# A change to a kernel

A Trainium2 kernel in Tile. Each change is traced through the code before it is run; then its result is given, and at the end why.

## The inputs

From the reference program:

~~~python
D_MODEL = 1024
BATCH = 1
SEQ = 256
DEPTH = 2
HEAD_DIM = 64
N_HEADS = D_MODEL // HEAD_DIM
ATTN_WIDTH = N_HEADS * HEAD_DIM
ATTN_SCALE = HEAD_DIM ** -0.5
N_MIXERS = 4
Q_BLOCK = 128
ROW_CHUNK = 128
REL_BUCKETS = 32
REL_MAX_DIST = 2048
DILATED_PAIRS = ((128, 1), (512, 4), (2048, 16))
SB_CLIP = 60.0
NSA_KV_HEADS = 4
NSA_GROUP = N_HEADS // NSA_KV_HEADS
NSA_KV_WIDTH = NSA_KV_HEADS * HEAD_DIM
NSA_CMP_LEN = 32
NSA_CMP_STRIDE = 16
NSA_CMP_HIDDEN = 256
NSA_SEL_BLOCK = 64
NSA_TOP_N = 16
NSA_WINDOW = 512
MOBA_BLOCK = 256
MOBA_TOP_K = 3
N_EXPERTS = 16
N_GROUPS = 4
EXPERTS_PER_GROUP = N_EXPERTS // N_GROUPS
MOE_TOP_K = 2
D_EXPERT = 256
MOE_BLOCK = 256
DEEPNORM_ALPHA = (2 * DEPTH) ** 0.25
DEEPNORM_BETA = (8 * DEPTH) ** -0.25
LN_EPS = 1e-5
NEG_INF = -1e30
FORCED_SCORE = 1e9
GROUP_HEADS = 4
GROUP_WIDTH = D_MODEL // N_GROUPS
HEAD_DIM_2 = GROUP_WIDTH // GROUP_HEADS
MIX_WIDTH = N_GROUPS * GROUP_WIDTH
CONV_WIDTH = 3
RWKV_DECAY_RANK = 64
RET_CHUNK = 128
def setup_inputs(seed=0):
    out = dict(first_inputs(seed))
    for name, value in second_inputs(seed + 1).items():
        if name != "x":
            out[name + "_2"] = value
    return out
def setup_inputs(seed=0):
    import zlib
    import numpy as np
    out = dict(_drawn_inputs(seed))
    spreads = {}
    factors = {'ffn1_norm_2': 3.624,
     'rwkv_w2_f_2': 8.0,
     'rwkv_w2_b_2': 8.0,
     'rwkv_a0_f_2': 4.785,
     'rwkv_a0_b_2': 4.973,
     'rwkv_a2_f_2': 4.368,
     'rwkv_a2_b_2': 4.38,
     'rwkv_k_k_2': 21.942,
     'rwkv_k_a_2': 5.891,
     'rwkv_lnx_g_2': 8.0,
     'rwkv_lnx_b_2': 30.454,
     'ret_gn_g_2': 7.527,
     'mla_q_a_norm_2': 8.0,
     'mla_kv_a_norm_2': 8.0,
     'ffn2_norm_2': 5.382,
     'final_norm_2': 8.29}
    for name, (base, spread) in spreads.items():
        noise = np.random.default_rng([zlib.crc32(name.encode()), seed]).standard_normal(out[name].shape)
        drawn = base * np.exp(spread * noise) if base else spread * noise
        out[name] = jnp.asarray(drawn.astype(out[name].dtype))
    for name, factor in factors.items():
        out[name] = (out[name] * factor).astype(out[name].dtype)
    return out
~~~

## The kernel

This version passes the check below. Parts that the changes do not touch are left out, as marked.

~~~python
import numpy as np
from contextlib import ExitStack
import concourse.bass as bass
import concourse.tile as tile
from concourse import mybir
F32 = mybir.dt.float32
F32R = mybir.dt.float32r
I32 = mybir.dt.int32
AF = mybir.ActivationFunctionType
OP = mybir.AluOpType
AX = mybir.AxisListType
T, D = 256, 1024
ALPHA = float(4 ** 0.25)
LN_EPS = 1e-5
NORM_EPS = 1e-6
GN_EPS = 64e-5
NEG = -1.0e30
SDEC = -float(np.exp(-0.5))
def col_tiles(w, n):
    f = w.shape[1]
    return np.ascontiguousarray(w.reshape(8, 128, f // n, n).transpose(2, 1, 0, 3))
def row_tiles(w, r):
    k, f = w.shape
    return np.ascontiguousarray(w.reshape(k // (128 * r), r, 128, f).transpose(0, 2, 1, 3)).reshape(-1, 128, r * f)
def consts():
# ... lines 26 to 34 left out
    def dil(d):
        return [np.where((d >= 0) & (d <= 128), 0, NEG), np.where((d >= 0) & (d % 4 == 0), 0, NEG),
                np.where((d >= 0) & (d % 16 == 0), 0, NEG)]
    m1 = np.concatenate(dil(d1[::-1]) + dil(d0[::-1]), axis=1).astype(f)
    sb = np.concatenate([d1 > 0, d0 > 0], axis=1)
    wt = np.broadcast_to(np.tile(np.array([4, 3, 2, 1], f), 2), (128, 8))
    rk = np.broadcast_to(np.tile(np.array([3, 2, 1, 0], f), 8), (128, 32))
# ... lines 42 to 51 left out
    hs = np.stack([p < 64, p >= 64], axis=1)
    def rot(n):
        r, h = np.zeros((128, 128), f), n // 2
        for o in range(0, 128, n):
            for k in range(h):
                r[o + h + k, o + k] = -1
                r[o + k, o + h + k] = 1
        return r
# ... lines 60 to 71 left out
def pack(I):
    g = lambda k: np.asarray(I[k])
    P = {}
# ... lines 75 to 139 left out
TURNS = "2131011110111101102111121111311110110011121112110111111111121"
RAW2 = 8
class Net:
    halves = (slice(0, 512), slice(512, 1024))
    def __init__(self, ctx, tc, A):
        self.tc, self.nc, self.A = tc, tc.nc, A
        self.ctx = ctx
        self.nraw = 4
        self.npt = 6
        self.grain = 512
        pool = lambda n, **k: ctx.enter_context(tc.tile_pool(name=n, **k))
        self.cp = pool("cp", bufs=1)
        self.wp = pool("wp", bufs=4)
        self.xp = pool("xp", bufs=2)
        self.rest = None
        self.ps = pool("ps", bufs=2, space=bass.MemoryType.PSUM)
        self.mh = self.cp.tile([128, 8], F32, name="mh")
        self.nc.vector.memset(self.mh, -0.5)
    def psum(self, n):
        self.wide = n
        return self.tc.tile_pool(name="pa", bufs=1, space=bass.MemoryType.PSUM)
    def psA(self):
        return self.pa.tile([128, self.wide], F32, name="psA", bufs=2048 // self.wide)
    def acc(self):
        return [[self.psA() for _ in range(2)] for _ in range(2)]
    def psB(self):
        return self.ps.tile([128, 512], F32, name="psB", bufs=2)
    def psC(self):
        return self.ps.tile([128, 512], F32, name="psC", bufs=2)
    def bcast(self, pool, ap, n, eng=None, **k):
        t = pool.tile([128, n], F32, **k) if pool is not None else self.row()
        (eng or self.nc.scalar).dma_start(out=t, in_=bass.AP(tensor=ap.tensor, offset=ap.offset, ap=[[0, 128], [1, n]]))
        return t
    def fetch(self, ap, piece=1024, ring=None, cut=1024):
        out = []
        for c in range(0, ap.shape[-1], piece):
            n = min(piece, ap.shape[-1] - c)
            raw = ring() if ring else self.wp.tile([128, 1024], F32, name="raw", bufs=self.nraw)
            for o in range(0, n, cut):
                m = min(n, o + cut)
                self.nc.sync.dma_start(out=raw[:, o:m], in_=ap[:, c + o:c + m])
            out.append((raw, n))
        return out
    def parts(self, raws, pool=(), ring=None, grain=None):
        grain = grain or self.grain
        for i, (raw, n) in enumerate(raws):
            hi, lo = ring() if ring else (self.wp.tile([128, 1024], F32R, name="w" + q, bufs=5) for q in ("hi", "lo"))
            for o in range(0, n, grain):
                r = slice(o, min(n, o + grain))
                self.split(hi[:, r], lo[:, r], raw[:, r], i in pool)
            yield hi, lo
    def wload(self, ap, piece=1024):
        n = ap.shape[-1]
        return [next(self.parts(self.fetch(ap[:, c:min(n, c + piece)], piece))) for c in range(0, n, piece)]
    def split(self, hi, lo, src, pool=False):
        self.hi = self.nc.scalar.activation(hi, src, AF.Copy)
        return (self.nc.gpsimd if pool else self.nc.vector).tensor_tensor(out=lo, in0=src, in1=hi.bitcast(F32), op=OP.subtract)
    def mm3(self, out, a, b, start, stop):
        mm = self.nc.tensor.matmul
        mm(out, a[0], b[0], start=start, stop=False)
        mm(out, a[0], b[1], start=False, stop=False)
        mm(out, a[1], b[0], start=False, stop=stop)
    def mm(self, out, a, b, start=True, stop=True):
        return self.nc.tensor.matmul(out, a, b, start=start, stop=stop)
    def proj_b(self, out, w, c0, n, x, ks=range(8)):
        for k in ks:
            s = slice(c0 + k * n, c0 + (k + 1) * n)
            self.mm3(out, (w[0][:, s], w[1][:, s]), (x[0][:, k, :], x[1][:, k, :]), k == 0, k == 7)
    def to_T(self, src, dst, kb, c, n, rev=False):
        nc = self.nc
        for h in range(0, n, 4):
            m = min(4, n - h)
            t = self.psC().rearrange("p (k c) -> p k c", c=128)
            for k in range(m):
                nc.tensor.transpose(t[:, k, :], src[:, (h + k) * 128:(h + k + 1) * 128], self.ident)
            a = dst[0][:, kb + h:kb + h + m, c * 128:(c + 1) * 128]
            b = dst[1][:, kb + h:kb + h + m, c * 128:(c + 1) * 128]
            if rev:
                a, b = a[:, :, ::-1], b[:, :, ::-1]
            self.split(a, b, t[:, :m, :])
    def new_T(self, tag="xT"):
        return tuple(self.sp.tile([128, 8, 256], F32R, name=tag + s, bufs=1) for s in "hl")
    def row(self):
        return self.xp.tile([128, D], F32, name="row", bufs=4)
    def rstd(self, ss, out, scale, eps, n=1):
        nc = self.nc
        nc.vector.tensor_scalar(ss, ss, scale, eps, op0=OP.mult, op1=OP.add)
        nc.gpsimd.tensor_tensor(out=out, in0=ss, in1=self.mh[:, :n], op=OP.pow)
    def rms(self, x, i, dst=None):
# ... lines 229 to 231 left out
        for c in range(2):
# ... lines 233 to 235 left out
            ss = self.xp.tile([128, 4], F32, name="ss", bufs=4)
# ... lines 237 to 246 left out
    def sum(self, out, x, scale, acc, f, c, s):
        a = acc[c][s.start // 512]
        a, b = (x[c][:, s], a) if f == "x" else (a, x[c][:, s])
        return self.nc.vector.scalar_tensor_tensor(out=out[c][:, s], in0=a, scalar=scale, in1=b, op0=OP.mult, op1=OP.add)
    def finish(self):
        if self.rest:
            self.rest()
            self.rest = None
    def new_x(self):
        return [self.xp.tile([128, D], F32, name="x", bufs=4) for _ in range(2)]
    def swiglu(self, x, n, l, ni):
        nc = self.nc
        with self.tc.tile_pool(name="ffn", bufs=1) as sp:
# ... lines 260 to 262 left out
            acc = self.acc()
            def down(f, h, w, c, halves=self.halves):
                cs = slice(c * 128, c * 128 + 128)
                for s in halves:
                    self.mm3(acc[c][s.start // 512], (h[0][:, cs], h[1][:, cs]), (w[0][:, s], w[1][:, s]), f == 0, f == 21)
            hs = [tuple(sp.tile([128, 256], F32R, name="h" + q, bufs=4) for q in "hl") for _ in range(2)]
            w = [q for f in range(2) for q in self.wload(self.A[n + "gu"][l, f])]
            wd = self.wload(self.A[n + "dn"][l, 0])
            for c in range(2):
# ... lines 272 to 276 left out
                sg = sp.tile([128, 256], F32, name="sg", bufs=2)
                nc.scalar.activation(sg, p[:, :256], AF.Silu)
                h = sp.tile([128, 256], F32, name="h", bufs=2)
# ... lines 280 to 286 left out
            for f in range(2, 23):
                if f < 22:
# ... lines 289 to 294 left out
                    sg = sp.tile([128, 256], F32, name="sg", bufs=2)
                    nc.scalar.activation(sg, p[:, 0, :], AF.Silu)
                    h = sp.tile([128, 256], F32, name="h", bufs=2)
                    nc.vector.tensor_tensor(out=h, in0=p[:, 1, :], in1=sg, op=OP.mult)
                    hs = tuple(sp.tile([128, 256], F32R, name="h" + q, bufs=4) for q in "hl")
# ... lines 300 to 313 left out
    def out_proj(self, yT, w, between):
        acc = self.acc()
        for n in range(2):
            for _ in self.out_part(acc, yT, w, n, n == 0, False):
                pass
        wd = [self.wload(w[n]) for n in (2, 3)]
        for c, n in ((0, 2), (0, 3), (1, 2), (1, 3)):
            self.out_rows(acc, yT, wd[n - 2], n, c, False, n == 3)
            if (c, n) == (1, 2):
                between(0, acc[0])
        return acc[1]
    def out_rows(self, acc, yT, wd, kb, c, first, last, then=None, halves=halves):
        for s in halves:
            for j in range(2):
                k, cs = 2 * kb + j, slice(c * 128, c * 128 + 128)
                self.mm3(acc[c][s.start // 512], (yT[0][:, k, cs], yT[1][:, k, cs]), (wd[j][0][:, s], wd[j][1][:, s]), first and j == 0, last and j == 1)
            if then:
                then(c, s)
    def out_part(self, acc, yT, w, kb, first, last, then=None):
        wd = self.wload(w[kb])
        for c in range(2):
            self.out_rows(acc, yT, wd, kb, c, first, last, then)
            yield
    def ln_rows(self, l, i):
        return [self.bcast(None, self.A["ln"][l, 2 * i + j], D, self.nc.sync if i else self.nc.scalar) for j in range(2)]
    def layer_norm(self, z, gb, y, pin=False, late=False):
        nc = self.nc
        keep = self.tc.keep_in_program_order if pin else lambda i: None
        st = y[:, :12].rearrange("p (s i) -> p s i", s=2)
        for s in range(2):
            nc.vector.bn_stats(out=st[:, s, :], in_=z[:, s * 512:(s + 1) * 512])
        m = self.xp.tile([128, 4], F32, name="ss", bufs=4)
        nc.vector.bn_aggr(out=m[:, 0:2], in_=st)
        self.rstd(m[:, 1:2], m[:, 2:3], 1.0, LN_EPS)
        def scale(s):
            return nc.vector.scalar_tensor_tensor(out=y[:, s], in0=z[:, s], scalar=m[:, 0:1], in1=gb[0][:, s], op0=OP.subtract, op1=OP.mult)
        def shift(s):
            self.end = nc.vector.scalar_tensor_tensor(out=y[:, s], in0=y[:, s], scalar=m[:, 2:3], in1=gb[1][:, s], op0=OP.mult, op1=OP.add)
            return self.end
        if late:
            self.steps = scale, shift
        else:
            for f in (scale, shift):
                for s in self.halves:
                    keep(f(s))
        return m
    def attention_out(self, x, yT, w, l):
# ... lines 361 to 369 left out
        def rows(c, acc):
            for s in self.halves:
                nc.vector.scalar_tensor_tensor(out=z[c][:, s], in0=x[c][:, s], scalar=ALPHA, in1=acc[s.start // 512], op0=OP.mult, op1=OP.add)
            xf[c] = self.row()
            for s in self.halves:
                t = self.psC()
                for k in range(4):
                    nc.tensor.transpose(t[:, k * 128:(k + 1) * 128], z[c][:, s.start + k * 128:s.start + (k + 1) * 128], self.ident)
                nc.scalar.activation(xf[c][:, s], t, AF.Copy)
            mv.append(self.layer_norm(z[c], gb, y[c], c == 0, c == 1))
        lg = self.cp1.tile([128, 2, 16], F32, name="lg")
        def product(c):
            for k in range(8):
                self.mm(p[:, :16], xf[c][:, k * 128:(k + 1) * 128], self.gr[:, k, :], k == 0, k == 7)
            nc.vector.scalar_tensor_tensor(out=lg[:, c, :], in0=p[:, :16], scalar=mv[c][:, 2:3], in1=self.br, op0=OP.mult, op1=OP.add)
        acc = self.out_proj(yT, w, rows)
# ... lines 386 to 390 left out
    def first_consts(self, pool):
        nc = self.nc
        t = self.cp.tile([128, 256], F32, name="c0t")
        nc.scalar.dma_start(out=t, in_=self.A["c1"][:, :256])
        self.ident, self.ones = t[:, :128], t[:, 128:]
        self.cp1 = pool
        t = pool.tile([128, 296], F32, name="c1t", bufs=1)
# ... lines 398 to 400 left out
        t = pool.tile([128, 256], F32R, name="c1r", bufs=1)
# ... lines 402 to 404 left out
        self.rw = pool.tile([128, 8, 16], F32, name="rw", bufs=1)
        nc.scalar.dma_start(out=self.rw, in_=self.A["rw"])
        self.rb = self.bcast(pool, self.A["rb"], 16, name="rb", bufs=1)
    def toeplitz(self, pool, dr):
        nc = self.nc
        work = pool.tile([128, 768], F32, name="s", bufs=2)
# ... lines 411 to 416 left out
        d = dr.tile([16, 384], F32, name="reld", bufs=1)
        nc.scalar.dma_start(out=d, in_=f)
        s = d[:, :]
        def load(h):
            t = pool.tile([128, 4, 256], F32, name=f"toep{h}", bufs=1)
            nc.sync.dma_start(out=t, in_=bass.AP(tensor=s.tensor, offset=s.offset + 4 * h * 384, ap=[[1, 128], [384, 4], [1, 256]]))
            return t
        return load
    def attend(self, P, v_of, o, nk, scale, tp=None, po=None):
        nc = self.nc
        pt = self.sp.tile([128, self.npt, 128], F32, name="pt", bufs=self.npt // 2 if self.npt < 6 else 2)
# ... lines 428 to 440 left out
    def evac(self, out, in_):
        self.ev = getattr(self, "ev", 0) + 1
        if self.ev % 2:
            self.nc.scalar.activation(out, in_, AF.Copy)
        else:
            self.nc.vector.tensor_copy(out, in_)
    lanes = tuple((h, slice(h * 64, h * 64 + 64), slice(64 - h * 64, 128 - h * 64)) for h in range(2))
    def stack_q(self, p, qs, place=lambda t: t, view=lambda t: t):
        for h, a, b in self.lanes:
            self.nc.scalar.activation(place(qs[a, h, :]), view(p[a, :256]), AF.Copy, scale=0.125)
        for h, a, b in self.lanes:
            self.nc.vector.scalar_tensor_tensor(out=place(qs[b, h, :]), in0=view(p[a, :256]), scalar=0.125,
                                                in1=place(qs[a, h, :].bitcast(F32)), op0=OP.mult, op1=OP.subtract)
    def stack_k(self, p, ks):
        for h, a, b in self.lanes:
            self.nc.scalar.activation(ks[a, h, 0, :], p[a, :256], AF.Copy)
        for h, a, b in self.lanes:
            self.nc.vector.tensor_tensor(out=ks[a, h, 1, :], in0=p[a, :256], in1=ks[a, h, 0, :].bitcast(F32), op=OP.subtract)
            self.nc.gpsimd.tensor_copy(ks[b, h, :, :], ks[a, h, :, :].bitcast(F32))
    def score(self, out, qs, ks, h, q, n):
        for i in range(2):
            self.mm(out, qs[:, h, q], ks[:, h, i, :n], i == 0, i == 1)
    def load_x(self, eng):
        x = self.new_x()
        for c in range(2):
            eng.dma_start(out=x[c], in_=self.A["x"][c])
        return x
    def dilated(self, c1):
        nc, A = self.nc, self.A
        with self.tc.tile_pool(name="dil", bufs=1) as sp, self.tc.tile_pool(name="dr", bufs=1, space=bass.MemoryType.DRAM) as dr:
# ... lines 471 to 486 left out
            def project(hp, out):
                qs = sp.tile([128, 3, 2, 256], F32R, name="qs", bufs=2)
                ks = sp.tile([128, 3, 2, 2, 256], F32R, name="ks", bufs=2)
                v = sp.tile([128, 2, 384], F32, name="v", bufs=2)
# ... lines 491 to 511 left out
            def scores(hp, hh, qt, qs, ks):
                h, n, q = 2 * hp + hh, 128 * (qt + 1), slice(qt * 128, qt * 128 + 128)
                bm = sp.tile([128, 3, 256], F32, name="bm", bufs=2)
# ... lines 515 to 519 left out
                s = sp.tile([128, 768], F32, name="s", bufs=2)
                mx = self.xp.tile([128, 4], F32, name="ss", bufs=4)
# ... lines 522 to 527 left out
            def attention(hp, qs, ks, v):
                ot = [sp.tile([128, 128], F32, name="ot", bufs=4) for _ in range(2)]
# ... lines 530 to 542 left out
            with self.psum(1024) as self.pa:
                prev = iter(())
                for hp in range(8):
                    cur = []
                    for i, _ in enumerate(project(hp, cur)):
# ... lines 548 to 550 left out
                        if hp == 0 and i == 7:
                            with self.tc.issue_after(self.hi.ins):
                                self.first_consts(c1)
                                md = sp.tile([128, 1152], F32, name="mdil")
# ... lines 555 to 572 left out
    def stick(self, x):
        nc, A = self.nc, self.A
        with self.tc.tile_pool(name="sb", bufs=1) as sp:
            self.sp = sp
            xT = self.new_T()
            v = sp.tile([128, 2, D], F32, name="vs")
            def columns(i, w, c):
                p = self.psB()
                for k in range(8):
                    s = slice(k % 4 * 256, k % 4 * 256 + 256)
                    cs = slice(c * 128, c * 128 + 128)
                    self.mm3(p[:, :256], (xT[0][:, k, cs], xT[1][:, k, cs]), (w[k // 4][0][:, s], w[k // 4][1][:, s]), k == 0, k == 7)
                self.evac(v[:, c, i * 256:i * 256 + 256], p[:, :256])
# ... lines 586 to 592 left out
            mk = sp.tile([128, 2, 2, 384], F32, name="msb")
# ... lines 594 to 596 left out
            def project(hp):
                w = self.wload(A["sqk"][hp])
                qs = sp.tile([128, 2, 256], F32R, name="qs", bufs=3)
                ks = sp.tile([128, 2, 2, 256], F32R, name="ks", bufs=3)
# ... lines 601 to 615 left out
            def weights(qs, ks):
# ... lines 617 to 620 left out
                z, e, s = (sp.tile([128, 768], F32, name=n, bufs=2) for n in ("z", "e", "sc"))
# ... lines 622 to 632 left out
            def values(hp, z):
                pt = sp.tile([128, 2, 3, 128], F32, name="pts", bufs=2)
                for hh in range(2):
                    t = self.psC()[:, :384].rearrange("p (k c) -> p k c", c=128)
                    for n, j in enumerate((2, 0, 1)):
                        nc.tensor.transpose(t[:, n, :], z[:, hh, j * 128:j * 128 + 128], self.ident)
                    self.evac(pt[:, hh, :, :], t)
                o = self.psC()
                for hh in range(2):
                    r = slice(hh * 64, hh * 64 + 64)
                    vs = slice(hp * 128 + hh * 64, hp * 128 + hh * 64 + 64)
                    self.mm(o[r, :256], v[:, 0, vs], pt[:, hh, :2, :], True, False)
                    self.mm(o[r, 128:256], v[:, 1, vs], pt[:, hh, 2, :], False, True)
                self.split(yT[0][:, hp, :], yT[1][:, hp, :], o[:, :256])
            with self.psum(512) as self.pa:
                qk, z = {}, {}
                for hp in range(10):
# ... lines 650 to 660 left out
    def hidden(self, p, gw):
        nc, sp = self.nc, self.sp
        sg = sp.tile([128, 256], F32, name="esg", bufs=2)
        nc.scalar.activation(sg, p[:, :256], AF.Silu)
        h = sp.tile([128, 256], F32, name="eh", bufs=2)
        nc.vector.scalar_tensor_tensor(out=h, in0=p[:, 256:], scalar=gw, in1=sg, op0=OP.mult, op1=OP.mult)
        return h
    def hidden_T(self, h):
        t = self.psC()
        for j in range(2):
            self.nc.tensor.transpose(t[:, j * 128:j * 128 + 128], h[:, j * 128:j * 128 + 128], self.ident)
        hT = self.sp.tile([128, 2, 128], F32, name="ehT", bufs=2)
        self.evac(hT, t[:, :256].rearrange("p (j s) -> p j s", j=2))
        return hT
    def router(self, l):
        nc = self.nc
        cp = self.cp1
        gb = cp.tile([128, 2, 8], F32, name="gb")
        nc.sync.dma_start(out=gb, in_=self.A["lnT"][l])
        self.gr = cp.tile([128, 8, 16], F32, name="gr")
        self.br = cp.tile([128, 16], F32, name="br")
        w = cp.tile([128, 8, 16], F32, name="rwb")
        q = cp.tile([128, 2, 16], F32, name="rq")
        for i, t in enumerate((self.gr, w)):
            m = nc.vector.tensor_tensor(out=t, in0=self.rw, in1=gb[:, i, :, None].to_broadcast([128, 8, 16]), op=OP.mult)
            if i == 0:
                self.tc.keep_in_program_order(m)
# ... lines 688 to 693 left out
    def moe(self, x, l):
        nc, A = self.nc, self.A
        v, tt, stt, act = nc.vector, nc.vector.tensor_tensor, nc.vector.scalar_tensor_tensor, nc.scalar.activation
        with self.tc.tile_pool(name="moe", bufs=1) as sp, self.psum(512) as self.pa:
            self.sp = sp
            homes = ["raw"] * 4 + ["whi", "wlo"] * 5 + ["raw2"] * RAW2
            count = iter(range(96))
            def ring():
                n = homes[next(count) % len(homes)]
                if n == "raw2":
                    return sp.tile([128, 1024], F32, name=n, bufs=RAW2)
                return self.wp.tile([128, 1024], F32, name="raw", bufs=4) if n == "raw" else self.wp.tile([128, 1024], F32, name="wf", tag=n, bufs=5)
            pair = lambda n: (2 * n, 2 * n + 1)
            raws = {(e, i): [] for e in range(16) for i in range(2)}
            todo = [(e, i, blocks[e, b][:, c * 1024:c * 1024 + 1024]) for n in range(8)
                    for i, blocks in enumerate((A["egu"][l], A["edn"][l][:, None]))
                    for b in range(2 - i) for c in range(2) for e in pair(n)]
            def fetch(ts):
                for e, i, ap in ts:
                    raws[e, i] += self.fetch(ap, ring=ring)
            fetch(todo[:len(homes)])
            sc = sp.tile([128, 32], F32, name="sc")
            bi = sp.tile([128, 32], F32, name="bi")
            cm = sp.tile([128, 8, 4, 6], F32, name="cm")
# ... lines 718 to 724 left out
            scale, shift = self.steps
            h0, h1 = self.halves
            with self.tc.manual_schedule(engines={mybir.EngineType.DVE}):
                for d in (1, 2, 3):
                    tt(out=cm[:, :, d:, d - 1], in0=b4[:, :, :4 - d], in1=b4[:, :, d:], op=OP.is_ge)
                    tt(out=cm[:, :, :4 - d, 2 + d], in0=b4[:, :, d:], in1=b4[:, :, :4 - d], op=OP.is_gt)
                rk = sp.tile([128, 8, 4], F32, name="rk")
                v.tensor_reduce(out=rk, in_=cm, axis=AX.X, op=OP.add)
                bm = sp.tile([128, 8, 4], F32, name="bm")
                stt(out=bm, in0=rk, scalar=1.5, in1=b4, op0=OP.is_lt, op1=OP.mult)
                gs = sp.tile([128, 8], F32, name="gs")
                v.tensor_reduce(out=gs, in_=bm, axis=AX.X, op=OP.add)
                g2 = gs.rearrange("p (c g) -> p c g", c=2)
                gx = sp.tile([128, 2], F32, name="gx")
                v.tensor_reduce(out=gx, in_=g2, axis=AX.X, op=OP.max)
                val = sp.tile([128, 2, 4], F32, name="val")
                for c in range(2):
                    stt(out=val[:, c, :], in0=g2[:, c, :], scalar=gx[:, c:c + 1], in1=self.wt8[:, :4], op0=OP.is_equal, op1=OP.mult)
                vx = sp.tile([128, 2], F32, name="vx")
                v.tensor_reduce(out=vx, in_=val, axis=AX.X, op=OP.max)
                og = sp.tile([128, 2, 4], F32, name="og")
                tt(out=og, in0=val, in1=vx[:, :, None].to_broadcast([128, 2, 4]), op=OP.is_equal)
                chosen = sp.tile([128, 8, 4], F32R, name="chosen")
                stt(out=chosen, in0=rk, scalar=1.5, in1=og.rearrange("p c g -> p (c g)")[:, :, None].to_broadcast([128, 8, 4]),
                    op0=OP.is_lt, op1=OP.mult)
                ch = chosen.rearrange("p (c g) e -> p c (g e)", c=2)
                scale(h0)
                rp = self.psC()
                self.mm(rp[:, :32], self.tri_r, chosen.rearrange("p g e -> p (g e)"), True, False)
                self.mm(rp[:, 16:32], self.ones_r, ch[:, 0, :], False, True)
                t = self.psC()
                for c in range(2):
                    self.mm(t[:, :16], self.ones_r, ch[:, c, :], c == 0, c == 1)
                rank = sp.tile([128, 2, 16], F32, name="rank")
                tt(out=rank, in0=rp[:, :32].rearrange("p (c e) -> p c e", c=2), in1=ch.bitcast(F32), op=OP.mult)
                P = sp.tile([128, 2, 16, 64], F32R, name="P")
                for c in range(2):
                    self.places(P[:, c, :8], rank[:, c, :8])
                ci = sp.tile([1, 1], I32, name="ci")
                v.tensor_reduce(out=ci, in_=t[0:1, 0:16], axis=AX.X, op=OP.max)
                shift(h0)
                self.split(xs[1][0][:, h0], xs[1][1][:, h0], x[1][:, h0])
# ... lines 767 to 769 left out
                for c in range(2):
                    self.places(P[:, c, 8:], rank[:, c, 8:])
            Pf = P.bitcast(F32)
            gt = sp.tile([128, 2, 16], F32, name="gt")
            tt(out=gt, in0=sc.rearrange("p (c e) -> p c e", c=2), in1=ch.bitcast(F32), op=OP.mult)
            dn = sp.tile([128, 4], F32, name="dn")
            v.tensor_reduce(out=dn[:, 0:2], in_=gt, axis=AX.X, op=OP.add)
            v.reciprocal(dn[:, 2:4], dn[:, 0:2])
            tt(out=gt, in0=gt, in1=dn[:, 2:4, None].to_broadcast([128, 2, 16]), op=OP.mult)
            def gather(k, b, t):
                for c in range(2):
                    for q in range(2):
                        self.mm(t, xs[c][q][:, k * 128:(k + 1) * 128], P[:, c, 8 * b:8 * b + 8, :], c == q == 0, c == q == 1)
                return t
            t0 = [gather(k, 0, self.psB()) for k in range(2)]
            rv = nc.values_load(ci[0:1, 0:1], min_val=0, max_val=256)
            with self.tc.If(rv > 64):
                self.overflow(x, l, rank, gt)
            fetch(todo[len(homes):])
            XT = sp.tile([128, 8, 1024], F32, name="XT")
            for k in range(8):
                self.evac(XT[:, k, :512], t0[k] if k < 2 else gather(k, 0, self.psA()))
            gw = sp.tile([128, 8], F32, name="gw")
            PT = sp.tile([128, 8, 256], F32R, name="PT")
            ys = {}
            def weights():
                t = self.psC()
                for n in range(8):
                    for c in range(2):
                        self.tc.keep_in_program_order(self.mm(t[:, n * 16:n * 16 + 16], Pf[:, c, 2 * n:2 * n + 2, :], gt[:, c, :], c == 0, c == 1))
                for i in range(2):
                    v.tensor_copy(gw[i * 64:i * 64 + 64, :], t[i * 64:i * 64 + 64, i:i + 127:18])
            def up(n):
                p = self.psB()
                for k in range(8):
                    for i, e in enumerate(pair(n)):
                        w = raws[e, 0][k // 2][0]
                        self.mm(p[i * 64:i * 64 + 64, :], XT[:, k, e * 64:e * 64 + 64], w[:, k % 2 * 512:k % 2 * 512 + 512], k == 0, k == 7)
                    if n == 0 and k == 1:
                        weights()
                    if n < 2 and k % 2:
                        j = 4 * n + k // 2
                        self.evac(XT[:, j, 512:], gather(j, 1, self.psA()))
                return p
            def back(acc, c, ns, first, last, parts=(0, 1)):
                for n in ns:
                    for i in parts:
                        for q in range(2):
                            self.mm(acc[i], PT[:, n, c * 128:(c + 1) * 128], ys[n][q][:, self.halves[i]], first and n == ns[0] and q == 0, last and n == ns[-1] and q == 1)
            def add(ns):
                for c in range(2):
                    acc = [self.psA() for _ in range(2)]
                    back(acc, c, ns, True, True)
                    for s, a in zip(self.halves, acc):
                        stt(out=x[c][:, s], in0=x[c][:, s], scalar=1.0 if ns[0] else ALPHA, in1=a, op0=OP.mult, op1=OP.add)
            p = up(0)
            for n in range(8):
                h = self.hidden(p, gw[:, n:n + 1])
                if n < 7:
                    p = up(n + 1)
                hT = self.hidden_T(h)
                y = [self.psA() for _ in range(2)]
                for i in range(2):
                    for j in range(2):
                        for r, e in enumerate(pair(n)):
                            r = slice(r * 64, r * 64 + 64)
                            self.mm(y[i][r, :], hT[:, j, r], raws[e, 1][j][0][:, self.halves[i]], j == 0, j == 1)
                t = self.psC()
                for c in range(2):
                    nc.tensor.transpose(t[:, c * 128:(c + 1) * 128], Pf[:, c, 2 * n:2 * n + 2, :].rearrange("p e s -> p (e s)"), self.ident)
                self.evac(PT[:, n, :], t[:, :256])
                if n in (2, 4, 6):
                    add((n - 2, n - 1))
                if n == 7:
                    acc = [self.psA() for _ in range(2)], [self.psB() for _ in range(2)]
                    for c in range(2):
                        back(acc[c], c, (6,), True, False)
                ys[n] = tuple(sp.tile([128, D], F32R, name="ye" + q, tag="y" + q, bufs=3) for q in "hl")
                for s, a in zip(self.halves, y):
                    self.split(ys[n][0][:, s], ys[n][1][:, s], a)
            for i in range(2):
                for c in range(2):
                    back(acc[c], c, (7,), False, True, (i,))
            y, gb = self.new_x(), self.ln_rows(l, 1)
            for c in range(2):
                with self.tc.issue_after(self.end.ins) if c else ExitStack():
                    for s, a in zip(self.halves, acc[c]):
                        tt(out=x[c][:, s], in0=x[c][:, s], in1=a, op=OP.add)
                if c == 0:
                    self.layer_norm(x[0], gb, y[0], True)
        self.rest = lambda: self.layer_norm(x[1], gb, y[1])
        return y
    def places(self, out, rank):
        n = rank.shape[-1]
        return self.nc.vector.tensor_tensor(out=out, in0=self.iota[:, None, :64].to_broadcast([128, n, 64]),
                                            in1=rank[:, :, None].to_broadcast([128, n, 64]), op=OP.is_equal)
    def xparts(self, x):
        xs = [tuple(self.sp.tile([128, D], F32R, name="xs" + q, tag="y" + q, bufs=3) for q in "hl") for _ in range(2)]
        for s in self.halves:
            self.split(xs[0][0][:, s], xs[0][1][:, s], x[0][:, s])
        return xs
    def overflow(self, x, l, rank, gt):
        nc, v, sp = self.nc, self.nc.vector, self.sp
        g2 = sp.tile([128, 2, 16], F32, name="gt2")
        v.scalar_tensor_tensor(out=g2, in0=rank, scalar=64.5, in1=gt, op0=OP.is_gt, op1=OP.mult)
        XT = sp.tile([128, 8, 1024], F32, name="XTo", tag="XT")[:, :, :256]
        for c in range(2):
            for k in range(0, 8, 4):
                t = self.psC()
                for j in range(4):
                    nc.tensor.transpose(t[:, j * 128:j * 128 + 128], x[c][:, (k + j) * 128:(k + j) * 128 + 128], self.ident)
                self.evac(XT[:, k:k + 4, c * 128:c * 128 + 128], t.rearrange("p (j s) -> p j s", j=4))
        y = self.acc()
        def load(ap):
            for j in range(2):
                raw = self.row()
                nc.sync.dma_start(out=raw, in_=ap[:, j * 1024:j * 1024 + 1024])
                yield raw
        for e in range(16):
            p = [self.psC() for _ in range(2)]
            for b in range(2):
                for j, w in enumerate(load(self.A["egu"][l, e, b])):
                    for i in range(2):
                        k = 4 * b + 2 * j + i
                        for c in range(2):
                            self.mm(p[c], XT[:, k, c * 128:c * 128 + 128], w[:, i * 512:i * 512 + 512], k == 0, k == 7)
            hs = [self.hidden(p[c], g2[:, c, e:e + 1]) for c in range(2)]
            hs = [self.hidden_T(h) for h in hs]
            for j, w in enumerate(load(self.A["edn"][l, e])):
                for c in range(2):
                    for i in range(2):
                        self.mm(y[c][i], hs[c][:, j, :], w[:, self.halves[i]], e == 0 and j == 0, e == 15 and j == 1)
        for c in range(2):
            for s, a in zip(self.halves, y[c]):
                v.scalar_tensor_tensor(out=x[c][:, s], in0=a, scalar=1.0 / ALPHA, in1=x[c][:, s], op0=OP.mult, op1=OP.add)
    def second_consts(self, pool):
        nc = self.nc
        W = 768 + 160 + 32 + 128 + 2 + 256 + 1536 + 2
        t = pool.tile([128, W], F32, name="c2t", bufs=1)
        nc.scalar.dma_start(out=t, in_=self.A["c2"])
        o = [0]
        def take(n):
            o[0] += n
            return t[:, o[0] - n:o[0]]
        g = [take(384).rearrange("p (a t) -> p a t", a=3) for _ in range(2)]
        self.gmask = [a[:, None, :, :].to_broadcast([128, 1, 3, 128]) for a in g]
        self.nmask = g[0][:, :1, :].to_broadcast([128, 4, 128])
        self.lmask = [take(32)[:, None, :].to_broadcast([128, 8, 32]) for _ in range(5)]
        self.id32 = take(32)[:, None, :].to_broadcast([128, 8, 32])
        self.bd, self.hsel, self.r64, self.r32 = take(128), take(2), take(128), take(128)
        self.decay = take(1536).rearrange("p (h i) -> p h i", h=4)
        inv = take(2)
        work = self.row()
        pi = work[:, :256].bitcast(I32)
        ap = self.A["pos"]
        nc.gpsimd.dma_start(out=pi, in_=bass.AP(tensor=ap.tensor, offset=ap.offset, ap=[[0, 128], [1, T]]))
        pf = work[:, 256:512]
        nc.vector.tensor_copy(pf, pi)
        self.cs = []
        c1 = 6.28125
        c2 = float(np.float32(2 * np.pi - c1) - np.float32(2 * np.pi - c1) % np.float32(2.0 ** -21))
        c3 = float(2 * np.pi - c1 - c2)
        for i in range(2):
            a = work[:, 512:768]
            nc.vector.tensor_scalar(a, pf, inv[:, i:i + 1], None, op0=OP.mult)
            for s in range(2):
                n = work[:, 768:]
                nc.vector.tensor_scalar(n, a, 1.0 / (2 * np.pi), 0.25 * (1 - s), op0=OP.mult, op1=OP.add)
                nc.vector.tensor_scalar(n, n, 12582912.0, None, op0=OP.add)
                nc.vector.tensor_scalar(n, n, -12582912.0, None, op0=OP.add)
                r = pool.tile([128, T], F32, name=f"rot{i}{s}", bufs=1)
                nc.vector.scalar_tensor_tensor(out=r, in0=n, scalar=-c1, in1=a, op0=OP.mult, op1=OP.add)
                nc.vector.scalar_tensor_tensor(out=r, in0=n, scalar=-c2, in1=r, op0=OP.mult, op1=OP.add)
                nc.vector.scalar_tensor_tensor(out=r, in0=n, scalar=-c3, in1=r, op0=OP.mult, op1=OP.add)
                if s == 0:
                    nc.vector.tensor_scalar(r, r, np.pi / 2, None, op0=OP.add)
                nc.vector.tensor_scalar(r, r, -3.1415925, 3.1415925, op0=OP.max, op1=OP.min)
                nc.scalar.activation(r, r, AF.Sin)
                self.cs.append(r)
    def mixers(self, x, l):
        nc, A = self.nc, self.A
        v, act, gp = nc.vector, nc.scalar.activation, nc.gpsimd
        tt, stt, ts = v.tensor_tensor, v.scalar_tensor_tensor, v.tensor_scalar
        with self.tc.tile_pool(name="mix", bufs=1) as sp:
            self.sp = sp
            bufs = {"t": 8, "kk": 2, "rq": 4, "la": 4, "u": 2, "S": 4, "R": 4, "U": 4, "ss8": 4, "f8": 6, "fac": 4, "KA": 4, "BE": 4,
                    "w5": 2}
            def new(name, n=256, dt=F32):
                return sp.tile([128, n] if isinstance(n, int) else n, dt, name=name, bufs=bufs.get(name, 1))
# ... lines 959 to 965 left out
            lnxg, lnxb, gng = (pb[:, None, i * 256:(i + 1) * 256].to_broadcast([128, 2, 256]) for i in range(3))
            w2, a2, g2 = (sw[:, i * 256:(i + 1) * 256] for i in range(3))
            hb = new("hb", 12)
            ts(hb, pp[:, 6:18], 0.5, None, op0=OP.mult)
            xT = self.new_T()
            self.rms(x, 3 * l + 1, xT)
            blocks = {}
            def chunk_parts(i):
                b = i // 2
                if b not in blocks:
                    blocks[b] = self.wload(A["wb"][l, b]) if b < 10 else self.wload(A["wc"][l])
                p = self.psA()
                n = 128 if i < 21 else 32
                self.proj_b(p[:n, :256], blocks[b][i % 2], 0, n, xT, range(4))
                yield
                self.proj_b(p[:n, :256], blocks[b][i % 2], 0, n, xT, range(4, 8))
                return p
            def whole(g):
                while True:
                    try:
                        next(g)
                    except StopIteration as e:
                        return e.value
            chunk = lambda i: whole(chunk_parts(i))
            def rows(i, dst):
                w = self.wload(A["wa"][l, i])
                for c in range(2):
                    yield from rows_of(w, c, dst)
            def rows_of(w, c, dst):
                p = self.psA()
                for k in range(8):
                    s = slice(k % 4 * 256, k % 4 * 256 + 256)
                    cs = slice(c * 128, c * 128 + 128)
                    self.mm3(p[:, :256], (xT[0][:, k, cs], xT[1][:, k, cs]), (w[k // 4][0][:, s], w[k // 4][1][:, s]), k == 0, k == 7)
                    if k == 3:
                        yield
                dst(c, p[:, :256])
                yield
            halves = lambda a: a.rearrange("p (c t) -> p c t", c=2)
            chs = lambda c: slice(c * 128, c * 128 + 128)
            vt = new("vt", [128, 2, 256])
            early = [(self.wload(A["wa"][l, 0]), vt)]
            def start(c):
                for w, a in early:
                    for _ in rows_of(w, c, lambda c, p: self.evac(a[:, c, :], p)):
                        pass
# ... lines 1012 to 1019 left out
            for h in range(2):
                w4 = self.row().rearrange("p (d a t) -> p d a t", d=2, a=2)
                LL = self.row()[:, :516].rearrange("p (d c t) -> p d c t", d=2, c=2)
                for d in range(2):
# ... lines 1024 to 1028 left out
                    for i in range(2):
                        act(wa[d, h][:, i, :], p[:, i * 256:(i + 1) * 256], AF.Tanh, scale=0.5,
                            bias=hb[:, 4 * i + 2 * d + h:4 * i + 2 * d + h + 1])
                    raw = new("t", 258).rearrange("p (c t) -> p c t", c=2)
                    gp.memset(raw[:, :, 128 * d:128 * d + 1], 0.0)
                    for c in range(2):
                        o, i = raw[:, c, inc(d)], wa[d, h][:, 0, chs(c)]
                        if d:
                            o, i = o[:, ::-1], i[:, ::-1]
                        v.tensor_tensor_scan(out=o, data0=i, data1=self.ones, initial=0.0, op0=OP.add, op1=OP.add)
                    e = LL[:, d]
                    tt(out=e, in0=raw, in1=raw[:, :, 64 - d:65 - d].to_broadcast([128, 2, 129]), op=OP.subtract)
                    f = fac[d, h] = new("fac", 1)
                    tt(out=f, in0=e[:, d, 128 * (1 - d):128 * (1 - d) + 1], in1=e[:, 1 - d, 128 * d:128 * d + 1], op=OP.subtract)
                    act(f, f, AF.Exp, scale=0.5 * SDEC)
                    BE[d, h] = new("BE")
                    act(halves(BE[d, h]), e[:, :, inc(d)], AF.Exp, scale=-0.5 * SDEC)
                    act(e, e, AF.Exp, scale=0.5 * SDEC)
                    E[d, h] = e
# ... lines 1048 to 1123 left out
            def rope32(p, n, q):
                t = new("t")
                self.evac(q[:n, :], p[:n, :256])
                p = self.psB()
                self.mm(p[:n, :256], self.r32[:n, :n], q[:n, :])
                tt(out=t[:n, :], in0=p[:n, :256], in1=sinm[:n, :], op=OP.mult)
                gp.tensor_tensor(out=q[:n, :], in0=q[:n, :], in1=cosm[:n, :], op=OP.mult)
                gp.tensor_tensor(out=q[:n, :], in0=q[:n, :], in1=t[:n, :], op=OP.add)
            def pieces():
# ... lines 1133 to 1157 left out
                def head(h):
                    r = slice(h % 2 * 64, h % 2 * 64 + 64)
                    ST = []
# ... lines 1161 to 1171 left out
                def silu2(c, p):
                    act(rg[:, c, :], p, AF.Tanh, scale=0.5)
                    stt(out=rg[:, c, :], in0=rg[:, c, :], scalar=1.0, in1=p, op0=OP.add, op1=OP.mult)
# ... lines 1175 to 1254 left out
                def parts():
                    for h in range(2):
                        self.split(yT[0][:, h, :], yT[1][:, h, :], u[h])
                    yield from self.out_part(acc, yT, A["wo"][l], 0, True, False)
                    for c in range(2):
                        self.to_T(rows8(yr)[:, c, :], yT, 4, c, 2)
                    yield from self.out_part(acc, yT, A["wo"][l], 2, False, False)
# ... lines 1262 to 1293 left out
            def fill():
                for _ in range(int(next(turns))):
                    next(todo, None)
            NT = new("NT", [128, 16, 128])
            F, H = new("F", [128, 16, 128]), new("H", [128, 8, 64])
# ... lines 1299 to 1314 left out
            G = {}
            def products(stage, d, hp):
                c = chunk_of(stage, d)
                t = self.row().rearrange("p (h a t) -> p h a t", h=2, a=4)
                for hh in two:
                    ar = AR[d, hp][half(hh), c, :, :]
                    p = self.psC()
                    self.mm(p[:, :256], KA[d, hp][half(hh), chs(c)], ar)
                    self.mm(p[:, 256:384], BE[d, hp][half(hh), chs(c)], ar[:, 1, :])
                    tt(out=t[:, hh:hh + 1, :3, :], in0=p[:, :384].rearrange("p (h a t) -> p h a t", h=1, a=3),
                       in1=self.gmask[d], op=OP.mult)
                G[stage, d, hp] = t
# ... lines 1327 to 1401 left out
            S, R, U = {}, {}, {}
# ... lines 1403 to 1487 left out
def build(tc, A, out, first=0, last=7):
    with ExitStack() as ctx:
# ... lines 1490 to 1492 left out
        with tc.tile_pool(name="c1", bufs=1) as c1:
# ... lines 1494 to 1501 left out
        c2 = ctx.enter_context(tc.tile_pool(name="c2", bufs=1))
# ... lines 1503 to 1515 left out
def kernel(**inputs):
# ... lines 1517 to 1519 left out
    arrays, A = {}, {}
    for name, a in pack(inputs).items():
        a = np.ascontiguousarray(a)
        arrays[f"in_{name}_dram"] = a
        A[name] = nc.dram_tensor(f"in_{name}_dram", a.shape, mybir.dt.from_np(a.dtype), kind="ExternalInput").ap()
    out = nc.dram_tensor("out_0_dram", (2, 128, D), F32, kind="ExternalOutput").ap()
# ... lines 1526 to 1530 left out
~~~

## The check

Each version is built for the chip and then run in the instruction-level simulator with its race detector on. The run must end, and the outputs must be finite and agree with the reference within bounds. A version can fail by a data race, a semaphore race, a deadlock, NaN or inf, wrong values, a read of memory that it has not written, or a refusal by the build. The simulator fills memory that was never written with NaN and refuses most reads of bytes that still belong to an earlier tile. Tile gives a tile its slot at its first write; tiles of one tag take their slots in the order in which the code first writes them, while other ready work may be reordered; a deadlock over slots is found when the kernel is built.

## Change 1, to the kernel above

~~~diff
--- before.py
+++ after.py
@@ -782,9 +782,6 @@
                         self.mm(t, xs[c][q][:, k * 128:(k + 1) * 128], P[:, c, 8 * b:8 * b + 8, :], c == q == 0, c == q == 1)
                 return t
             t0 = [gather(k, 0, self.psB()) for k in range(2)]
-            rv = nc.values_load(ci[0:1, 0:1], min_val=0, max_val=256)
-            with self.tc.If(rv > 64):
-                self.overflow(x, l, rank, gt)
             fetch(todo[len(homes):])
             XT = sp.tile([128, 8, 1024], F32, name="XT")
             for k in range(8):
@@ -821,8 +818,13 @@
                     acc = [self.psA() for _ in range(2)]
                     back(acc, c, ns, True, True)
                     for s, a in zip(self.halves, acc):
-                        stt(out=x[c][:, s], in0=x[c][:, s], scalar=1.0 if ns[0] else ALPHA, in1=a, op0=OP.mult, op1=OP.add)
+                        if ns[0]:
+                            tt(out=z[c][:, s], in0=z[c][:, s], in1=a, op=OP.add)
+                        else:
+                            stt(out=z[c][:, s], in0=x[c][:, s], scalar=ALPHA, in1=a, op0=OP.mult, op1=OP.add)
+            z = self.new_x()
             p = up(0)
+            rv = nc.values_load(ci[0:1, 0:1], min_val=0, max_val=256)
             for n in range(8):
                 h = self.hidden(p, gw[:, n:n + 1])
                 if n < 7:
@@ -850,14 +852,17 @@
             for i in range(2):
                 for c in range(2):
                     back(acc[c], c, (7,), False, True, (i,))
-            y, gb = self.new_x(), self.ln_rows(l, 1)
+            gb = self.ln_rows(l, 1)
+            with self.tc.If(rv > 64):
+                self.overflow(x, z, l, rank, gt)
+            y = self.new_x()
             for c in range(2):
                 with self.tc.issue_after(self.end.ins) if c else ExitStack():
                     for s, a in zip(self.halves, acc[c]):
-                        tt(out=x[c][:, s], in0=x[c][:, s], in1=a, op=OP.add)
+                        tt(out=z[c][:, s], in0=z[c][:, s], in1=a, op=OP.add)
                 if c == 0:
-                    self.layer_norm(x[0], gb, y[0], True)
-        self.rest = lambda: self.layer_norm(x[1], gb, y[1])
+                    self.layer_norm(z[0], gb, y[0], True)
+        self.rest = lambda: self.layer_norm(z[1], gb, y[1])
         return y
     def places(self, out, rank):
         n = rank.shape[-1]
@@ -868,40 +873,37 @@
         for s in self.halves:
             self.split(xs[0][0][:, s], xs[0][1][:, s], x[0][:, s])
         return xs
-    def overflow(self, x, l, rank, gt):
+    def overflow(self, x, z, l, rank, gt):
         nc, v, sp = self.nc, self.nc.vector, self.sp
         g2 = sp.tile([128, 2, 16], F32, name="gt2")
         v.scalar_tensor_tensor(out=g2, in0=rank, scalar=64.5, in1=gt, op0=OP.is_gt, op1=OP.mult)
-        XT = sp.tile([128, 8, 1024], F32, name="XTo", tag="XT")[:, :, :256]
-        for c in range(2):
-            for k in range(0, 8, 4):
-                t = self.psC()
-                for j in range(4):
-                    nc.tensor.transpose(t[:, j * 128:j * 128 + 128], x[c][:, (k + j) * 128:(k + j) * 128 + 128], self.ident)
-                self.evac(XT[:, k:k + 4, c * 128:c * 128 + 128], t.rearrange("p (j s) -> p j s", j=4))
-        y = self.acc()
+        XT = sp.tile([128, 8, 1024], F32, name="XTo", tag="XT")
         def load(ap):
             for j in range(2):
                 raw = self.row()
                 nc.sync.dma_start(out=raw, in_=ap[:, j * 1024:j * 1024 + 1024])
                 yield raw
-        for e in range(16):
-            p = [self.psC() for _ in range(2)]
-            for b in range(2):
-                for j, w in enumerate(load(self.A["egu"][l, e, b])):
+        for c in range(2):
+            xT = XT[:, :, c * 128:c * 128 + 128]
+            for k in range(0, 8, 4):
+                t = self.psC()
+                for j in range(4):
+                    nc.tensor.transpose(t[:, j * 128:j * 128 + 128], x[c][:, (k + j) * 128:(k + j) * 128 + 128], self.ident)
+                self.evac(xT[:, k:k + 4, :], t.rearrange("p (j s) -> p j s", j=4))
+            y = [self.psA() for _ in range(2)]
+            for e in range(16):
+                p = self.psC()
+                for b in range(2):
+                    for j, w in enumerate(load(self.A["egu"][l, e, b])):
+                        for i in range(2):
+                            k = 4 * b + 2 * j + i
+                            self.mm(p, xT[:, k, :], w[:, i * 512:i * 512 + 512], k == 0, k == 7)
+                hT = self.hidden_T(self.hidden(p, g2[:, c, e:e + 1]))
+                for j, w in enumerate(load(self.A["edn"][l, e])):
                     for i in range(2):
-                        k = 4 * b + 2 * j + i
-                        for c in range(2):
-                            self.mm(p[c], XT[:, k, c * 128:c * 128 + 128], w[:, i * 512:i * 512 + 512], k == 0, k == 7)
-            hs = [self.hidden(p[c], g2[:, c, e:e + 1]) for c in range(2)]
-            hs = [self.hidden_T(h) for h in hs]
-            for j, w in enumerate(load(self.A["edn"][l, e])):
-                for c in range(2):
-                    for i in range(2):
-                        self.mm(y[c][i], hs[c][:, j, :], w[:, self.halves[i]], e == 0 and j == 0, e == 15 and j == 1)
-        for c in range(2):
-            for s, a in zip(self.halves, y[c]):
-                v.scalar_tensor_tensor(out=x[c][:, s], in0=a, scalar=1.0 / ALPHA, in1=x[c][:, s], op0=OP.mult, op1=OP.add)
+                        self.mm(y[i], hT[:, j, :], w[:, self.halves[i]], e == 0 and j == 0, e == 15 and j == 1)
+            for s, a in zip(self.halves, y):
+                v.tensor_tensor(out=z[c][:, s], in0=z[c][:, s], in1=a, op=OP.add)
     def second_consts(self, pool):
         nc = self.nc
         W = 768 + 160 + 32 + 128 + 2 + 256 + 1536 + 2
~~~

### Trace

1. The hunks in order.
 - Hunk 1 removes `rv = nc.values_load(...)`, the `If` and the `overflow` call between the first two gathers and `fetch(todo[len(homes):])`.
 - Hunk 2 makes `add` write `z` instead of `x`, adds `z = self.new_x()` (tag `x`, `bufs=4`), and puts `values_load` after `p = up(0)`.
 - Hunk 3 moves `ln_rows` (two `row` tiles) ahead of an `If` placed after the last `back`. `y = self.new_x()` follows the `If`, and the final sums, both norms and `self.rest` use `z`.
 - Hunk 4 rewrites `overflow`: the token half `c` is outermost, it uses two `psA` at a time and one `psC` for `p`, tag `XT` is kept, and the result is added to `z`.

2. Arithmetic of `add`. It is called at n = 2, 4, 6 with (0,1), (2,3), (4,5).
 - For (0,1), `ns[0]` is 0, so `z = ALPHA*x + a`. This writes every column, because both halves of each `c` are covered.
 - For (2,3) and (4,5), `z = z + a`. At the end `tt(out=z..., in1=a)` adds pairs 6 and 7 from `acc`.
 - The old code scaled x by ALPHA once in the same call, so the sum is equal.
 - Is `z` bound when the closure runs? `z = self.new_x()` precedes the n loop, and the first call is at n = 2. It is.

3. Scale of the overflow term. Formerly `x += y/ALPHA` ran before the ALPHA multiply, giving `ALPHA*x + y`. Now `z += y` runs after ALPHA was applied, so the factor is rightly gone.
 - `x` must still be the unmodified input when `overflow` transposes it. No remaining line after the split writes `x`: `add` and the final sums now write `z`.
 - `g2` is `(rank > 64.5) * gt`. Both tiles have one buffer in `sp`, and no later tile of those names is made, so they survive to the later position.

4. The `x` tag has four slots. On entry `x` holds two. The attention inputs, and whatever lines 361 to 369 allocate, are left out; their last printed reader is the late `scale`, which reads the attention's z[1], and that comes early in `moe`.
 - `z` is first written at n = 2 and takes the other two slots. Live: x0, x1, z0, z1.
 - `y[0]` is first written by `bn_stats` in `layer_norm(z[0], ...)`, after the `If`. Could it wait for ever? It needs an `x` slot, and the last readers of `x` are the n = 2 `add` and the transposes in `overflow`, both earlier in the code. None waits on `y`.
 - `y[1]` is first written in `self.rest` and takes the other released slot. `z[1]` stays live until then, as `x[1]` did in the old code. The next stage again starts with two `x` tiles and a pending third, the same occupancy as before.

5. PSUM at the new position. The `psA` tag has 2048/512 = 4 banks; `psB` and `psC` have two each, eight in all.
 - At n = 7, `y` takes two `psA`, `acc[0]` takes two more, and `acc[1]` takes both `psB`. All four `acc` tiles live across the `If`.
 - The split into `ys[7]` frees the two `psA` of `y`. It is traced before the final `back((7,))`, which reads `ys[7]`, so nothing in the `If` can be needed for it.
 - `overflow` at c = 0 allocates two `psA`: the freed pair. At e = 15 the group closes, the two adds into `z` read the pair, and it is free.
 - At c = 1 two more `psA` are asked for. Would they fall on `acc[0]`, whose readers come after the `If`, and close a cycle? Slots come from a free pool, so the pair just released serves. The old shape with `self.acc()` would have needed four; this one never needs more than two at once.
 - `psB` is not touched in `overflow`.

6. `psC` in `overflow`. The transposes use one each with an evacuation. For expert 0, `p` takes a slot, `hidden` reads it, `hidden_T` takes another, and `evac` frees that. Expert 1's `p` waits only on earlier reads. Two slots suffice, with `esg`, `eh` and `ehT` at two buffers each.
 - Accumulation flags: `p` starts at k = 0, which is b = 0, j = 0, i = 0, and stops at k = 7. `y[i]` starts at e = 0, j = 0 and stops at e = 15, j = 1.
 - The two `y[i]` lie in different banks, so one start cannot clear the other's bits. The PSUM page of the Trainium skill says a first matmul clears bits over its own 2 KiB bank and quadrants only, and leaves data alone. The closed groups in `acc` are therefore untouched by matmuls in other banks.

7. The `row` ring has four slots. `ln_rows` writes two by DMA before the `If`, and they live until `rest`. `load` writes a row, yields it, and the matmuls read it before the generator makes the next. One free slot would already suffice, and two remain.
 - Earlier rows, `xf` and the first norm's `gb`, have their last printed reads before the `If`: the router product and the `scale`/`shift` steps.
 - Order in the tag is gb, gb, then overflow rows, matching the code. The `gb` DMA can be in flight at the branch, but its reader `scale` depends on the tile and gets its wait from Tile.

8. Tag `XT`, one buffer. `XT` is now first and `XTo` second. `XT` is last read by `up(7)`, called at n = 6, before the `If`; no reader of `XT` follows it. So `XTo` can take the slot.
 - Is anything unwritten in `XTo` read? For each c the evacuations at k = 0 and k = 4 fill `xT[:, 0:8, :]`, columns `c*128` to `c*128+128`. The matmuls read only `xT[:, k, :]` of the same c. The rest of the tile is never read.

9. Shapes and engines. `xT[:, k, :]` is [128,128], `w[:, i*512:...]` is [128,512] and `p` is [128,512] fp32, one bank. `hT[:, j, :]` is [128,128]. The sums into `z` have one PSUM input and one SBUF input on the Vector engine, within the PSUM page's limit of one tensor input from PSUM.

10. The condition. `ci` is written by `tensor_reduce` in the manually scheduled block, and the `values_load` comes later in the code, so its read has a tracked dependency. `ci` has one buffer and no later writer. The value `rv` is loaded once per `moe` and nothing printed rewrites it before `If(rv > 64)`.
 - With the branch not taken, `z`, `acc` and `gb` are all written by code outside it.
 - With it taken, the DVE adds into `z` inside precede the final adds in code order on the same bytes, and Tile orders them.

11. Order constraints after the branch. For c = 0 the sums and a pinned `layer_norm` set `self.end`. For c = 1 `issue_after(self.end.ins)` queues Vector work behind it. Both instructions lie after the `If`, so the edge does not run backwards through it. `y[0]` needs only the released `x` slots.

12. Weighing. The SBUF tags and sizes do not grow. The riskiest new access is the allocation of `psA` for c = 1 in `overflow` while `acc[0]` holds two banks. It is closed by `y = [self.psA() for _ in range(2)]` inside the `c` loop, with its two reads into `z` ending each trip. Second is `y` in tag `x`, closed by the first write of `y[0]`, in `layer_norm`, standing after the last read of `x`. The forecast is a pass; the remaining doubt is the unseen allocations in `attention_out`.

Verdict before the run: it passes the check (chance of passing: 80 in 100).

### Result

The version deadlocked.

~~~text
DeadlockException: Deadlock detected!
Tile row_4808 (needed by I-4789, BassTileConditionalBlock from kernel.py::856) is waiting for a slot of tag 'row' (without tag= or offset=, a tile's tag is its name) of pool 'xp' (bufs=4); only 2 of that tag's slots are held (by row_4785, row_4787), but this control-flow block can't start until as many are free as its body uses.
Tile whi_6077 (needed by I-6079, InstActivation from kernel.py::195) is waiting for a slot of tag 'whi' (without tag= or offset=, a tile's tag is its name) of pool 'wp' (bufs=5); all of that tag's slots are held by whi_5953, whi_5961, whi_5969, whi_5977, whi_6069.
Tile raw_6305 (needed by I-6306, InstDMACopy from kernel.py::180) is waiting for a slot of tag 'raw' (without tag= or offset=, a tile's tag is its name) of pool 'wp' (bufs=4); all of that tag's slots are held by raw_6075, raw_6198, raw_6206, raw_6297.
If the tiles on a line above must be live at the same time, raise bufs= for their tag or give some of them another tag.
  line 1528, in kernel: with tile.TileContext(nc) as tc:
~~~

## Trying a fix

The first line says that I-4789, the If block, lacks slots of `row`: `row_4785` and `row_4787` hold two of four, and the block cannot start until as many are free as its body uses. The two are the `gb` pair that change 1's `gb = self.ln_rows(l, 1)` writes before the block; their readers, the norms, follow it. `load` makes far more than four rows, so two free slots do not do, though they are used one after another. Step 7 counted live rows. Step 5 makes the same slip: the body makes four `psA` tiles, two per `c`, while `acc[0]` holds two of four banks. The `whi` and `raw` waits belong to later code, likely behind the block. A repair must write `gb` after the block and make only two `psA` tiles inside it.

~~~diff
--- before.py
+++ after.py
@@ -853,8 +853,7 @@
                 for c in range(2):
                     back(acc[c], c, (7,), False, True, (i,))
-            gb = self.ln_rows(l, 1)
             with self.tc.If(rv > 64):
                 self.overflow(x, z, l, rank, gt)
-            y = self.new_x()
+            y, gb = self.new_x(), self.ln_rows(l, 1)
             for c in range(2):
                 with self.tc.issue_after(self.end.ins) if c else ExitStack():
@@ -884,4 +883,5 @@
                 nc.sync.dma_start(out=raw, in_=ap[:, j * 1024:j * 1024 + 1024])
                 yield raw
+        y = [self.psA() for _ in range(2)]
         for c in range(2):
             xT = XT[:, :, c * 128:c * 128 + 128]
@@ -891,5 +891,4 @@
                     nc.tensor.transpose(t[:, j * 128:j * 128 + 128], x[c][:, (k + j) * 128:(k + j) * 128 + 128], self.ident)
                 self.evac(xT[:, k:k + 4, :], t.rearrange("p (j s) -> p j s", j=4))
-            y = [self.psA() for _ in range(2)]
             for e in range(16):
                 p = self.psC()
~~~

With `gb` written after the block, all four `row` slots can be free when it starts, as they could for the old block. The body now names two `psA` tiles, the number that `acc[0]` leaves. The second `c` reuses them: its first matmul starts a new group and must wait for the reads into `z`, a dependency Tile tracks. `psC`, `esg`, `eh` and `ehT` have no reader pending across the block. The doubt left is an allocation in left-out lines. Chance of passing: 85 in 100.

The patched version passed the check.

The run confirms that the pair cures the fault for the check; the patched version was not run on a chip. Neither hunk was run alone, so it is not proven that the `psA` hunk was needed. What is given up is the start of the two `gb` loads ahead of the block; the sums into `z` and the late place of the `If` stay. The word "must" above is too strict for `gb`: the message also names another tag as a remedy.

## Why change 1 failed

The rule is the build's own: a conditional block is placed as one unit, and the slots that its body uses and its tiles do not already hold must be free before it starts. A tile held across the block and read after it, by work that depends on the block, can never give its slot up in time. Before the change the `If` stood ahead of `y, gb = self.new_x(), self.ln_rows(l, 1)` and of the first printed `psA` tile of `moe`, which protected both tags.

On a chip. The build stops while the instructions are being ordered, so no program exists and nothing reaches a chip.

The trace in hindsight. Step 7 went wrong. It listed the right facts, two `gb` rows live until `rest` and a ring of four, then said "One free slot would already suffice, and two remain". It assumed that slots inside the `If` are handed out one by one as `load` yields, as in straight-line code. Setting `gb = self.ln_rows(l, 1)` above the `If`, its readers below, and the many `self.row()` calls inside side by side would have shown the hold.

Step 5 made the same assumption for `psA`: "never needs more than two at once". Step 12 repeated it, calling the `psA` point closed by the allocation inside the `c` loop, which is what makes the body request four. The patched version requests two, so it does not have that risk; a `psA` deadlock was not shown by either run. Step 12 also put the remaining doubt in `attention_out`, while the deciding lines were all printed.

To carry over. When a change moves a conditional block past an allocation, or an allocation ahead of the block, or adds tiles to its body, list for each tag the tiles that the body itself does not use and that are held across the block and read after it, and require the remaining slots to cover all the slots that the body uses (at most the tag's `bufs`), not only its peak under one-by-one reuse.
